# A change to a kernel

A Trainium2 kernel in Tile. Each change is traced through the code before it is run; then its result is given, and at the end why.

## The inputs

From the reference program:

~~~python
D_MODEL = 2048
BATCH = 1
SEQ = 256
DEPTH = 1
HEAD_DIM = 128
GDN_HEADS = 8
MOBA_HEADS = 8
GDN_WIDTH = GDN_HEADS * HEAD_DIM
MOBA_WIDTH = MOBA_HEADS * HEAD_DIM
MIX_WIDTH = GDN_WIDTH + MOBA_WIDTH
CONV_WIDTH = 4
GDN_CHUNK = 64
MOBA_BLOCK = 256
MOBA_TOPK = 3
MOBA_Q_CHUNK = 32
N_GROUPS = 4
EXPERTS_PER_GROUP = 8
N_EXPERTS = N_GROUPS * EXPERTS_PER_GROUP
TOPK_IN_GROUP = 2
D_EXPERT = 512
EXPERT_ROW_BLOCK = 128
RMS_EPS = 1e-6
NEG_INF = -1e30
IN_SPLITS = (GDN_WIDTH, GDN_WIDTH, GDN_WIDTH, GDN_WIDTH, GDN_HEADS, GDN_HEADS, MOBA_WIDTH, MOBA_WIDTH, MOBA_WIDTH)
IN_PROJ_WIDTH = 4 * GDN_WIDTH + 2 * GDN_HEADS + 3 * MOBA_WIDTH
kernel_name = 'hybrid_gdn_moba_hier_moe_block'
_drawn_inputs = setup_inputs
def setup_inputs(seed: int = 0) -> dict:
    key = jax.random.key(seed)
    ks = jax.random.split(key, 20)
    f32 = jnp.float32
    def nrm(k, shape, scale):
        return jax.random.normal(k, shape, f32) * scale
    x = nrm(ks[0], (BATCH, SEQ, D_MODEL), 1.0)
    norm_mix_w = 1.0 + nrm(ks[1], (DEPTH, D_MODEL), 0.02)
    w_in = nrm(ks[2], (DEPTH, D_MODEL, IN_PROJ_WIDTH), D_MODEL ** -0.5)
    gdn_conv_w = nrm(ks[3], (DEPTH, CONV_WIDTH, 3 * GDN_WIDTH), CONV_WIDTH ** -0.5)
    gdn_A_log = jnp.log(jax.random.uniform(ks[4], (DEPTH, GDN_HEADS), f32, 1.0, 16.0))
    dt = jnp.exp(jax.random.uniform(ks[5], (DEPTH, GDN_HEADS), f32, float(np.log(1e-3)), float(np.log(1e-1))))
    gdn_dt_bias = dt + jnp.log(-jnp.expm1(-dt))
    gdn_out_norm_w = 1.0 + nrm(ks[6], (DEPTH, HEAD_DIM), 0.02)
    moba_out_norm_w = 1.0 + nrm(ks[7], (DEPTH, HEAD_DIM), 0.02)
    w_out = nrm(ks[8], (DEPTH, MIX_WIDTH, D_MODEL), MIX_WIDTH ** -0.5)
    norm_ffn_w = 1.0 + nrm(ks[9], (DEPTH, D_MODEL), 0.02)
    w_router_group = nrm(ks[10], (DEPTH, D_MODEL, N_GROUPS), D_MODEL ** -0.5)
    b_router_group = nrm(ks[11], (DEPTH, N_GROUPS), 0.01)
    w_router_expert = nrm(ks[12], (DEPTH, D_MODEL, N_EXPERTS), D_MODEL ** -0.5)
    b_router_expert = nrm(ks[13], (DEPTH, N_EXPERTS), 0.01)
    w_expert_gate = nrm(ks[14], (DEPTH, N_EXPERTS, D_MODEL, D_EXPERT), D_MODEL ** -0.5)
    w_expert_up = nrm(ks[15], (DEPTH, N_EXPERTS, D_MODEL, D_EXPERT), D_MODEL ** -0.5)
    w_expert_down = nrm(ks[16], (DEPTH, N_EXPERTS, D_EXPERT, D_MODEL), D_EXPERT ** -0.5)
    norm_final_w = 1.0 + nrm(ks[17], (D_MODEL,), 0.02)
    return {'x': x, 'norm_mix_w': norm_mix_w, 'w_in': w_in, 'gdn_conv_w': gdn_conv_w,
            'gdn_A_log': gdn_A_log, 'gdn_dt_bias': gdn_dt_bias, 'gdn_out_norm_w': gdn_out_norm_w,
            'moba_out_norm_w': moba_out_norm_w, 'w_out': w_out, 'norm_ffn_w': norm_ffn_w,
            'w_router_group': w_router_group, 'b_router_group': b_router_group,
            'w_router_expert': w_router_expert, 'b_router_expert': b_router_expert,
            'w_expert_gate': w_expert_gate, 'w_expert_up': w_expert_up,
            'w_expert_down': w_expert_down, 'norm_final_w': norm_final_w}
def setup_inputs(seed=0):
    import zlib
    import numpy as np
    out = dict(_drawn_inputs(seed))
    spreads = {}
    factors = {'gdn_out_norm_w': 3.711,
     'b_router_group': 23.316,
     'norm_final_w': 7.977,
     'moba_out_norm_w': 3.942,
     'norm_ffn_w': 2.849,
     'b_router_expert': 8.0}
    for name, (base, spread) in spreads.items():
        noise = np.random.default_rng([zlib.crc32(name.encode()), seed]).standard_normal(out[name].shape)
        drawn = base * np.exp(spread * noise) if base else spread * noise
        out[name] = jnp.asarray(drawn.astype(out[name].dtype))
    for name, factor in factors.items():
        out[name] = (out[name] * factor).astype(out[name].dtype)
    return out
~~~

## The kernel

This version passes the check below. Parts that the changes do not touch are left out, as marked.

~~~python
import itertools
from contextlib import ExitStack
import concourse.bass as bass
import concourse.tile as tile
from concourse import mybir
from concourse._compat import with_exitstack
F32 = mybir.dt.float32
F32R = mybir.dt.float32r
BF = mybir.dt.bfloat16
I32 = mybir.dt.int32
AF = mybir.ActivationFunctionType
OP = mybir.AluOpType
AX = mybir.AxisListType
PSUM = bass.MemoryType.PSUM
DRAM = bass.MemoryType.DRAM
D = 2048
T = 256
HD = 128
NK = D // 128
NE = 32
EB, NATB = 8, 3
FE = 512
SL = 64
EPS = 1e-6
BIG = 1e30
NX, NA = 2, 5
FIRST = "x" * NX + "a" * NA + "mrm"
ROUND = "x" * NX + "a" * NA + "mm"
NQ = NE // 4
PFI, PF0 = 3, 1
# ... lines 31 to 38 stand in the diff
@with_exitstack
def tile_block(ctx, tc, x, norm_mix_w, w_in, conv_w, A_log, dt_bias, gonw, monw, w_out, nfw,
               w_rg, b_rg, w_re, b_re, w_g, w_u, w_d, nfinal, out, dbg=None):
    nc = tc.nc
    def dump(name, ap):
        if dbg is not None and name in dbg:
            nc.sync.dma_start(dbg[name], ap)
    pool = ctx.enter_context
    cst = pool(tc.tile_pool(name="cst", bufs=1))
    xp = pool(tc.tile_pool(name="xp", bufs=1))
    pp = pool(tc.tile_pool(name="pp", bufs=1, space=PSUM))
    drp = pool(tc.tile_pool(name="drp", bufs=1, space=DRAM))
    wxm = pool(tc.tile_pool(name="wxm", bufs=1, reuse_waits="tile"))
    rawp = pool(tc.tile_pool(name="rawp", bufs=1, reuse_waits="tile"))
    keep = pool(tc.tile_pool(name="keep", bufs=1, reuse_waits="tile"))
    lstk = ExitStack()
    late = lstk.enter_context(tc.tile_pool(name="late", bufs=1))
    ring = lstk.enter_context(tc.tile_pool(name="ring", bufs=1))
    xtp = pool(tc.tile_pool(name="xtp", bufs=1, side="right", reuse_waits="tile"))
    pre = ExitStack()
    prc = pre.enter_context(tc.tile_pool(name="prc", bufs=1, side="right"))
    order = ExitStack()
    order.enter_context(tc.manual_schedule())
    def ps_proj(name):
        return pp.tile([128, 512], F32, name=name, tag="pj", bufs=4)
    def ps_tmp(name):
        return pp.tile([128, 512], F32, name=name, tag="pt", bufs=4)
    xs = xp.tile([128, 2, D], F32, name="xs")
    xv = x.rearrange("o (b p) d -> (o p) b d", p=128)
    def load_x(c0, n):
        for b in range(2):
            nc.sync.dma_start(xs[:, b, c0:c0 + n], xv[:, b, c0:c0 + n])
    rn = xp.tile([16, 128], F32, name="rn")
    nc.sync.dma_start(rn, norm_mix_w.rearrange("o (c p) -> (o c) p", p=128))
    load_x(0, 512)
    di = prc.tile([128, 128], I32, name="di")
    nc.gpsimd.iota(di, pattern=[[1, 128]], base=0, channel_multiplier=-1)
    ident = cst.tile([128, 128], F32, name="ident")
    nc.vector.tensor_scalar(ident, di, 0.0, None, op0=OP.is_equal)
    mhalf = cst.tile([128, 16], F32, name="mhalf")
    nc.vector.memset(mhalf, -0.5)
    halves_ = prc.tile([128, 2, 8], F32, name="halves")
    nc.vector.memset(halves_[:, 0], 0.5)
    nc.vector.memset(halves_[:, 1], -0.5)
    ones1 = prc.tile([128, 1], F32, name="ones1")
    nc.vector.memset(ones1, 1.0)
    nc.scalar.copy(ones1, mhalf[:, 0:1])
    nc.vector.memset(ones1, 1.0)
    nfe = cst.tile([128, 16], F32, name="nfe")
    colw = prc.tile([128, 114], F32, name="colw")
    nfr = prc.tile([128, 16], F32, name="nfr")
    cw = lambda tap, c: colw[:, tap * 24 + c:tap * 24 + c + 1]
    nmc = lambda k: colw[:, 98 + k:99 + k]
    gocol = colw[:, 96:97]
    mocol = colw[:, 97:98]
    xhl = [[xtp.tile([128, NK // 2, T], F32R, name="xt" + c, tag="xw", bufs=2 * NX) for _ in range(2)] for c in "hl"]
    xh, xl = ([t[k // 8][:, k % 8] for k in range(NK)] for t in xhl)
    work = pre.enter_context(tc.tile_pool(name="work", bufs=1, side="right"))
    def wt(name, shape, tag=None, bufs=2, dt=F32):
        return work.tile(shape, dt, name=name, tag=tag or name, bufs=bufs)
    r0 = wt("r0", [128, 128], "E", EB)
    nc.gpsimd.dma_start(r0[0:96], conv_w.rearrange("o t (c p) -> (o t c) p", p=128))
# ... lines 101 to 126 left out
    def norm_steps():
# ... lines 128 to 137 left out
        nc.vector.tensor_scalar(rr, rr, 1.0 / D, EPS, op0=OP.mult, op1=OP.add)
# ... lines 139 to 142 left out
        for b in range(2):
            nc.vector.tensor_scalar(dg[:, b], ident, rr[:, b:b + 1], None, op0=OP.mult)
        for _ in range(3):
            yield
        pR = ps_tmp("pR")
        nc.tensor.matmul(pR[:, 0:256], dg[:, 2], dg[:, 0:2].rearrange("p b t -> p (b t)"), start=True, stop=True)
        nc.scalar.copy(R, pR[:, 0:256])
    def x_step(k):
        pt = ps_tmp("px")
        for b in range(2):
            nc.tensor.transpose(pt[:, b * 128:(b + 1) * 128], xs[:, b, k * 128:(k + 1) * 128], ident)
        nc.scalar.activation(xh[k], pt[:, 0:256], AF.Copy, scale=nmc(k))
# ... lines 155 to 163 left out
    def load(n):
        kind, hf = chunks[n // 16]
        src = w_out if kind == "wo" else w_in
        c0, k0 = base[kind] + hf * 512, n % 16
# ... lines 168 to 170 left out
        v = src[0, k0 * 128:(k0 + 2) * 128, c0:c0 + 512].rearrange("(k p) c -> p k c", p=128)
# ... lines 172 to 212 left out
    def push(gen, delay=0, tail=False):
        tasks.append([clock[0] + delay, gen, tail])
# ... lines 215 to 231 left out
    iot = cst.tile([128, SL], F32, name="iot")
# ... lines 233 to 240 left out
    pba = ps_tmp("pba")
    fold = prc.tile([32, 16], F32, name="fold")
    def more_consts():
        nc.gpsimd.iota(iot, pattern=[[1, SL]], base=1, channel_multiplier=0, allow_small_or_imprecise_dtypes=True)
# ... lines 245 to 275 left out
    def decay_task():
        bas = wt("bas", [32, T], "s2", 4)
        nc.scalar.copy(bas, pba[0:32, 0:256])
        nc.vector.tensor_add(fold, ident[0:32, 0:16], ident[0:32, 16:32])
        yield 2
        pz = ps_tmp("pzz")
# ... lines 282 to 291 left out
        nc.scalar.activation(sa, sa, AF.Exp, scale=-1.0)
# ... lines 293 to 295 left out
        nc.vector.tensor_scalar(sc[:, :, 0:8], sa[:, :, 0:8], 1.0, None, op0=OP.add)
# ... lines 297 to 299 left out
        nc.vector.tensor_scalar(sb, sa, 2.0, None, op0=OP.add)
# ... lines 301 to 304 left out
        for n in (17, 15, 13, 11):
            nc.vector.scalar_tensor_tensor(sc, sc, 1.0 / n, sb, op0=OP.add, op1=OP.mult)
        yield 2
        for n in (9, 7, 5, 3):
            nc.vector.scalar_tensor_tensor(sc, sc, 1.0 / n, sb, op0=OP.add, op1=OP.mult)
        nc.vector.scalar_tensor_tensor(sc, sc, 1.0, sa, op0=OP.add, op1=OP.mult)
        nc.vector.tensor_scalar(zz, zz, 0.0, None, op0=OP.max)
        nc.vector.scalar_tensor_tensor(sp, sc, 2.0, zz, op0=OP.mult, op1=OP.add)
# ... lines 313 to 316 left out
        pg = ps_tmp("pg")
# ... lines 318 to 320 left out
        rows = prc.tile([128, 2, 8, 2], F32, name="rows")
        nc.vector.tensor_copy(rows[:, 1], pg[:, 0:16].rearrange("p (b h) -> p h b", b=2))
        nc.vector.tensor_sub(rows[:, 0], rows[:, 1], sp[:, :, 0:8].rearrange("p b h -> p h b"))
# ... lines 324 to 326 left out
        pr = ps_tmp("pr")
        nc.tensor.transpose(pr[:32, 0:128], rows.rearrange("p a h b -> p (a h b)"), ident)
# ... lines 329 to 334 left out
    def decay(hf):
# ... lines 336 to 350 left out
        for H in heads:
# ... lines 352 to 355 left out
            decayed.add(H)
# ... lines 357 to 360 left out
    def conv_silu(pb, c0, dst):
        for hp in (0, 2):
            q = [quarter(pb, hp + i) for i in range(2)]
            cc = [wt("cc", [128, 2, T], "E", EB) for _ in range(2)]
            ss_, ts = [c[:, 0] for c in cc], [c[:, 1] for c in cc]
            for i in range(2):
                nc.vector.tensor_mul(ss_[i], q[i], R)
                nc.vector.scalar_tensor_tensor(ts[i], q[i], cw(3, c0 + hp + i), R, op0=OP.mult, op1=OP.mult)
            yield 2
            for tap in (2, 1, 0):
                s = 3 - tap
                for i in range(2):
                    nc.vector.scalar_tensor_tensor(ts[i][:, s:T], ss_[i][:, 0:T - s], cw(tap, c0 + hp + i), ts[i][:, s:T],
                                                   op0=OP.mult, op1=OP.add)
            yield 2
            for i in range(2):
                nc.scalar.activation(dst(hp + i), ts[i], AF.Silu)
# ... lines 378 to 381 left out
    def qk_task(hf, la, pb):
        c0 = base["gk"] if la == 0 else base["gq"]
# ... lines 384 to 388 left out
        yield from conv_silu(pb, c0 // 128 + 4 * hf, dst)
        for h in range(4):
            s2 = wt("s2", [128, T], "s2", 4)
            nc.scalar.activation(s2, kq[4 * hf + h][:, la], AF.Square)
            sqs.append(s2)
            if h % 2:
                yield 2
        if la == 0:
            pss[hf] = ps_tmp("pss")
# ... lines 398 to 406 left out
        nc.vector.tensor_scalar(rk[:, 0], psv[:, 0], EPS, None, op0=OP.add)
        nc.vector.tensor_scalar(rk[:, 1], psv[:, 1], EPS, float(HD), op0=OP.add, op1=OP.mult)
# ... lines 409 to 413 left out
        scaled.add(hf)
        yield 1
        for h in range(6):
            if h < 4:
# ... lines 418 to 421 left out
                p0 = ps_tmp("pA0")
# ... lines 423 to 425 left out
                p1 = ps_tmp("pA1")
# ... lines 427 to 433 left out
        side.append(inverse(hf))
# ... lines 435 to 441 left out
    def inverse(hf):
# ... lines 443 to 447 left out
        for _ in range(6):
            yield
        nc.vector.memset(UB.rearrange("p j k -> p (j k)")[:, 0:1024:33], -1.0)
        for j in range(30, -1, -1):
# ... lines 452 to 455 left out
            nc.vector.tensor_reduce(YB[:, :, j:j + 1], pr, axis=AX.X, op=OP.add, negate=True)
            yield
        for _ in range(6):
# ... lines 459 to 472 left out
    def blocks(t, off, rows):
        return bass.AP(tensor=t.tensor, offset=t.offset + off, ap=[[BS // 4, 32], [128, rows], [1, 32]])
    def v_task(hf, pb):
        vs = {}
        def dst(h):
            vs[h] = wt("vT", [128, T], "s2", 4)
            return vs[h]
# ... lines 480 to 482 left out
        for h in range(4):
            H = 4 * hf + h
            pv = ps_tmp("pv")
            bv[H] = wt("bv", [128, 2, 128], "bv", 5)
            for b in range(2):
                nc.tensor.transpose(pv[:, b * 128:(b + 1) * 128], vs[h][:, b * 128:(b + 1) * 128], ident)
            for b in range(2):
                nc.scalar.activation(bv[H][:, b], pv[:, b * 128:(b + 1) * 128], AF.Copy, scale=bq[hf][:, 0, h, b:b + 1])
            yield 1
    def z_evac(hf, pb):
        z = wt("zs", [128, 2, 512], "nat", NATB)
        for b in range(2):
            nc.scalar.activation(z[:, b], pb[b], AF.Silu, scale=rr[:, b:b + 1])
        for h in range(4):
            zs[4 * hf + h] = z[:, :, h * 128:(h + 1) * 128]
    def out_head(og, h, wcol):
        pt = ps_tmp("pto")
        for b in range(2):
            nc.tensor.transpose(pt[:, b * 128:(b + 1) * 128], og[:, b], ident)
        mh, ml = mx["h", h // 8][:, h % 8], mx["l", h // 8][:, h % 8]
        nc.scalar.activation(mh, pt[:, 0:256], AF.Copy, scale=wcol)
# ... lines 504 to 506 left out
    def head_task(H):
# ... lines 508 to 512 left out
        for n in (32, 64):
            pz = ps_tmp("pz")
# ... lines 515 to 526 left out
            py = ps_tmp("py")
            pyv = py[:, 0:256].rearrange("p (b t) -> p b t", b=2)
# ... lines 529 to 532 left out
            if n == 32:
# ... lines 534 to 537 left out
                nc.scalar.activation(y[c, 1, :, a], pyv[c, :, 0:n], AF.Copy, scale=-1.0)
# ... lines 539 to 542 left out
        pu = ps_tmp("pu")
# ... lines 544 to 546 left out
        pu = ps_tmp("pu")
# ... lines 548 to 550 left out
        pu = ps_tmp("pu")
# ... lines 552 to 554 left out
        po = ps_tmp("po")
# ... lines 556 to 561 left out
        for b in range(2):
            nc.scalar.activation(og[:, b], po[:, b * 128:(b + 1) * 128], AF.Square, scale=rq[:, b:b + 1],
                                 accum_out=so[:, b:b + 1])
        yield 1
        nc.vector.tensor_scalar(so, so, 1.0 / HD, EPS, op0=OP.mult, op1=OP.add)
# ... lines 567 to 578 left out
    scale = HD ** -0.5
# ... lines 580 to 588 left out
    def att_task(hf):
        halves = ((0, slice(0, 128)), (1, slice(128, 384)))
        mxs = {}
        for h in range(6):
            if h < 4:
                H = 4 * hf + h
                k_, q_ = kq[8 + H][:, 0], kq[8 + H][:, 1]
                ps = ps_tmp("psc")
# ... lines 597 to 600 left out
                nc.vector.scalar_tensor_tensor(s, NEGD, -(2.0 ** -(H + 1)) / scale, ps[:, 0:384],
                                               op0=OP.mult, op1=OP.add)
                m = wt("mx", [128, 2], "so", 6)
                for b, sl in halves:
                    nc.vector.reduce_max(m[:, b:b + 1], s[:, sl], axis=AX.X)
                nc.vector.tensor_scalar(m, m, -scale, None, op0=OP.mult)
                mxs[h] = m
            if 1 <= h < 5:
# ... lines 609 to 611 left out
                for b, sl in halves:
                    nc.scalar.activation(s[:, sl], s[:, sl], AF.Exp, bias=mxs[h - 1][:, b:b + 1], scale=scale,
                                         accum_out=rs[H][:, b:b + 1])
            if h >= 2:
                H = 4 * hf + h - 2
                pt = ps_tmp("ptp")
                for c in range(3):
                    nc.tensor.transpose(pt[:, c * 128:(c + 1) * 128], PT[H][:, 0, c * 128:(c + 1) * 128], ident)
# ... lines 620 to 627 left out
    def mv_evac(hf, pb):
        mvv[hf] = wt("mv", [128, 2, 512], "nat", NATB)
        for b in range(2):
            nc.scalar.activation(mvv[hf][:, b], pb[b], AF.Copy, scale=rr[:, b:b + 1])
    def pv_task(hf, gap):
        pos, ogs, sos = {}, {}, {}
        for h in range(8):
            if h < 4:
# ... lines 636 to 638 left out
                po = ps_tmp("pmo")
# ... lines 640 to 647 left out
                for b in range(2):
                    nc.scalar.activation(og[:, b], po[:, b * 128:(b + 1) * 128], AF.Square, scale=rs[H][:, b:b + 1],
                                         accum_out=so[:, b:b + 1])
                pos[h], ogs[h], sos[h] = po, og, so
            if 1 <= h < 5:
                so = sos[h - 1]
                nc.vector.tensor_scalar(so, so, 1.0 / HD, EPS, op0=OP.mult, op1=OP.add)
# ... lines 655 to 665 left out
    def keep_warm(n):
        pw = ps_tmp("pw")
        for _ in range(n):
            nc.tensor.matmul(pw[:, 0:128], ident, ident, start=True, stop=True)
    pc = ps_tmp("pc")
    nc.tensor.transpose(pc[:, 0:16], rn, ident[:16, :16])
    nc.vector.tensor_copy(colw[:, 98:114], pc[:, 0:16])
    def column_steps():
        pc = ps_tmp("pc")
        nc.tensor.transpose(pc[:, 0:98], r0[:98], ident[:98, :98])
        nc.tensor.transpose(pc[:, 128:144], r1, ident[:16, :16])
# ... lines 677 to 693 left out
    for n in range(16 * 14):
        kind, hf = chunks[n // 16]
        k = n % 16
        if k == 0:
            pb = [ps_proj("pj0"), ps_proj("pj1")]
# ... lines 699 to 743 left out
    prt = ps_tmp("prt")
    prv = prt[:, 0:72].rearrange("p (b n) -> p b n", b=2)
    def transpose_x2(k, pt):
        for b in range(2):
            nc.tensor.transpose(pt[:, b * 128:(b + 1) * 128], xs[:, b, k * 128:(k + 1) * 128], ident)
# ... lines 749 to 753 left out
    def last_columns(pb):
        xt = [ring.tile([128, 512], F32, name="xt4", tag="hi", bufs=SPB) for _ in range(2)]
        for b, c0, n in ((0, 0, 512), (1, 0, 256), (1, 256, 256)):
            sl = slice(1536 + c0, 1536 + c0 + n)
            nc.vector.tensor_add(xs[:, b, sl], xs[:, b, sl], pb[b][:, c0:c0 + n])
        sl = slice(1536, 2048)
        nc.scalar.activation(pb[0], xs[:, 0, sl], AF.Square, accum_out=s2p[:, 0, 3:4])
        nc.vector.scalar_tensor_tensor(pb[1], xs[:, 1, sl], 1.0, xs[:, 1, sl], op0=OP.mult, op1=OP.mult,
                                       accum_out=s2p[:, 1, 3:4])
        pt = [ps_tmp("px2") for _ in range(2)]
        for b in range(2):
            for k in range(4):
                f0 = 1536 + k * 128
                nc.tensor.transpose(pt[b][:, k * 128:(k + 1) * 128], xs[:, b, f0:f0 + 128], ident)
# ... lines 768 to 772 left out
    def residual(c, pb):
        n = 512
        for c0 in range(c * 512, (c + 1) * 512, n):
            for b in range(2):
                nc.vector.tensor_add(xs[:, b, c0:c0 + n], xs[:, b, c0:c0 + n], pb[b][:, c0 - c * 512:c0 - c * 512 + n])
        for b in range(2):
            nc.scalar.activation(pb[b], xs[:, b, c * 512:(c + 1) * 512], AF.Square, accum_out=s2p[:, b, c:c + 1])
    def router_task(c):
        xts = {}
        for k in range(4 * c, 4 * c + 6):
            if k < 4 * c + 4:
                pt = transpose_x2(k, ps_tmp("px2"))
                xts[k] = late.tile([128, T], F32, name="xt", bufs=3)
                if k % 2:
                    nc.scalar.copy(xts[k], pt[:, 0:256])
                else:
                    nc.vector.tensor_copy(xts[k], pt[:, 0:256])
            if k > 4 * c + 1:
                route(k - 2, xts[k - 2])
            yield 1
    def kind_from(n):
        return itertools.islice(itertools.chain(FIRST, itertools.cycle(ROUND)), n, None)
    wx, ready, used = {"x": [], "e": []}, [], [0]
    def raw_tiles(n):
        return [rawp.tile([128, 2, 512], F32, name="acc", tag="raw", bufs=RAWB) for _ in range(n)]
    def next_kind():
        used[0] += 1
        return next(kind_from(used[0] - 1))
    def wslot(kind):
        if kind == "r":
            return raw_tiles(4)
        if kind == "x":
            if len(wx["x"]) < 2 * NX:
                ts = [xtp.tile([128, 2048], F32, name="wx", tag="xw", bufs=2 * NX) for _ in range(2)]
            else:
                ts = wx["x"][-2 * NX:][:2]
            wx["x"] += ts
        elif kind == "a":
            if len(wx["e"]) < NA:
                ts = [wx["a"].tile([128, 4096], F32, name="we", tag="we", bufs=NA)]
            else:
                ts = wx["e"][-NA:][:1]
            wx["e"] += ts
        else:
            ts = [wxm.tile([128, 4096], F32, name="wm", tag="wm", bufs=2)]
        return [t.rearrange("p (k c) -> p k c", c=512) for t in ts]
    def fetch(srcs):
        ks = [next_kind() for _ in srcs]
        m = 2 if len(FIRST) < used[0] <= len(FIRST) + 4 else 1
        yield ks[0]
        a, b = [wslot(k) for k in ks]
        if len(a) == len(b) == 2:
            a, b = [a[0], b[0]], [a[1], b[1]]
        steps = []
        for j, (ts, src) in enumerate(zip((a, b), srcs)):
            p = 8 // (m * len(ts))
            for i in range(m * len(ts)):
                first = 2 if "r" in ks and ks[j] != "r" else i / (m * len(ts))
                steps.append((first, j, ts[i // m][:, i % m * p:(i % m + 1) * p], src[:, i * p:(i + 1) * p]))
        for i, (_, j, t, v) in enumerate(sorted(steps, key=lambda s: s[:2])):
            if i:
                yield ks[j]
            nc.sync.dma_start(t, v)
        yield [[ts[i * len(ts) // 8][:, i % (8 // len(ts))] for i in range(8)] for ts in (a, b)]
    def quad_loads(g):
        es = range(4 * g, 4 * g + 4)
        for half in range(2):
            for w in (w_g, w_u):
# ... lines 841 to 867 stand in the diff
        if asked[0] is None:
            gen[0] += 1
            gen[1] = quad_loads(gen[0])
            next(gen[1])
        t = next(gen[1])
        while t is not None and not isinstance(t, str):
            ready.append(t)
            t = next(gen[1], None)
        asked[0] = t
    def weights():
        while not ready:
            load_step()
        return ready.pop(0)
    def pieces(name, shape):
        return [keep.tile(shape, F32R, name=name + c, tag="p" + c, bufs=SPB // 3) for c in "hl"]
    def parts(half, h, later=False):
        src = xs[:, :, half * 1024:(half + 1) * 1024].rearrange("p b (i k) -> p b k i", k=8)[:, :, 2 * h:2 * h + 2]
        hi, lo = pieces("x", [128, 2, 2, 128])
        nc.scalar.copy(hi, src)
        low = lambda: nc.vector.tensor_sub(lo, src, hi.bitcast(F32))
        if later:
            return hi, lo, low
        low()
        return hi, lo
    due, first_parts = 0, []
    for n in range(16 * 14, NT):
        _, c = chunks[n // 16]
        if n % 16 == 0:
            pb = [ps_proj("pj0"), ps_proj("pj1")]
        stream(n)
        unit_N(pb, n, mx["h", n % 16 // 8][:, n % 8], mx["l", n % 16 // 8][:, n % 8])
        tick(3)
        if n % 16 == 15:
            if c < 3:
                residual(c, pb)
                push(router_task(c), 2, True)
            else:
                while tasks:
                    tick(8)
                nc.vector.reduce_sum(r2a, s2p[:, :, 0:3], axis=AX.X)
                nc.vector.tensor_scalar(r2a, r2a, 1.0 / D, EPS, op0=OP.mult, op1=OP.add)
                last_columns(pb)
        if "a" not in wx and all(t[2] for t in tasks):
            pre.close()
            wx["a"] = pool(tc.tile_pool(name="wxa", bufs=1, side="right", reuse_waits="tile"))
        else:
            may = {"x": n >= 16 * 14 + PF0, "a": "a" in wx, "m": n >= NT - 7, "r": False}
            if may[asked[0]] and n >= due:
                due = max(due, n - 4) + (PFI if asked[0] == "x" else 2 * PFI)
                load_step()
        if n in (NT - 5, NT - 2):
            first_parts.append(parts(0, len(first_parts), n == NT - 2))
    dump("x2", xs)
    lstk.close()
    ep = pool(tc.tile_pool(name="ep", bufs=1, reuse_waits="tile"))
    st = lambda n, shape, dt=F32: ep.tile(shape, dt, name=n)
    def one_hots(g):
        oh = ep.tile([128, 2, 4, SL], F32R, name="oh", bufs=1)
        for b in range(2):
            nc.vector.tensor_tensor(oh[:, b], iot[:, None, :].to_broadcast([128, 4, SL]),
                                    slot[:, b, 4 * g:4 * g + 4, None].to_broadcast([128, 4, SL]), op=OP.is_equal)
        return oh
    def to_hidden(ph, k0):
        hT = ep.tile([128, 2, 4 * SL], F32, name="hT", bufs=HT)
        nc.vector.tensor_tensor(hT, ph.rearrange("p (k s) -> p k s", k=2),
                                nfe[:, k0:k0 + 2, None].to_broadcast([128, 2, 4 * SL]), op=OP.mult)
        return hT
    def gather(oh, half, h, xp=None):
        ph = ps_tmp("ph")
        hi, lo = xp or parts(half, h)
        for w in (hi, lo):
            for b in range(2):
                for i in range(2):
                    nc.tensor.matmul(ph[:, i * 256:(i + 1) * 256], w[:, b, i],
                                     oh[:, b].rearrange("p e s -> p (e s)"), start=(w is hi and i + b == 0),
                                     stop=(w is lo and b == 1), skip_group_check=True)
        return to_hidden(ph, 8 * half + 2 * h)
    def hidden(pgu, half, hT, h, pr, ws):
        for i in range(2):
            kk = 2 * h + i
            for j in range(2):
                c0 = (2 * pr + j) * SL
                nc.tensor.matmul(pgu[j * SL:(j + 1) * SL], hT[:, i, c0:c0 + SL], ws[j][kk],
                                 start=(half + kk == 0), stop=(half == 1 and kk == 7))
    def banks():
        return [[ps_proj("pgate"), ps_proj("pup")] for _ in range(2)]
    def first_part():
        oh, pgu = one_hots(0), banks()
        first_parts[1][2]()
        first_parts[1] = first_parts[1][:2]
        ws = weights()
        hTs = [gather(oh, 0, h, first_parts[h]) for h in range(2)]
        more = [parts(0, h) for h in range(2, 4)]
        for h in range(4):
            if h == 2:
                hTs += [gather(oh, 0, i, more[i - 2]) for i in range(2, 4)]
            hidden(pgu[0][0], 0, hTs[h], h, 0, ws)
# ... lines 965 to 967 left out
    nc.vector.scalar_tensor_tensor(r2, s2p[:, :, 3], 1.0 / D, r2a, op0=OP.mult, op1=OP.add)
    nc.gpsimd.tensor_tensor(r2, r2, mhalf[:, 0:2], op=OP.pow)
    lg = st("lg", [128, 2, 36])
    for b in range(2):
        nc.vector.scalar_tensor_tensor(lg[:, b], prv[:, b], r2[:, b:b + 1], brow, op0=OP.mult, op1=OP.add)
# ... lines 973 to 978 left out
    def first_max(src, shape, mx, oh, one):
        idx = dsc[:, 32 - shape[-1]:32]
        idx = (idx[:, None, :] if len(shape) == 3 else idx[:, None, None, :]).to_broadcast(shape)
        nc.vector.reduce_max(mx, src, axis=AX.X)
        yield
        nc.vector.tensor_tensor(oh, src, mx.to_broadcast(shape), op=OP.is_equal)
# ... lines 985 to 992 left out
    for _ in first_max(el, E8, m1, o1, eone):
        next(groups, None)
    nc.vector.scalar_tensor_tensor(em, o1, -BIG, el, op0=OP.mult, op1=OP.add)
# ... lines 996 to 998 left out
    pq, pn = ps_tmp("pq"), ps_tmp("pn")
# ... lines 1000 to 1011 left out
    for _ in second:
# ... lines 1013 to 1016 left out
    slot = st("slot", [128, 2, 32])
    nc.vector.scalar_tensor_tensor(slot, pq[:, 0:64].rearrange("p (b e) -> p b e", b=2), 1.0, Mb,
                                   op0=OP.add, op1=OP.mult)
# ... lines 1020 to 1032 left out
    nc.vector.tensor_scalar(w1, w2, 1.0, None, op0=OP.add)
# ... lines 1034 to 1041 left out
    nc.vector.scalar_tensor_tensor(key, pn[:, 0:32], float(SL), dsc, op0=OP.is_gt, op1=OP.mult)
# ... lines 1043 to 1051 left out
    nc.vector.scalar_tensor_tensor(GO, slot, SL + 0.5, GM, op0=OP.is_gt, op1=OP.mult)
# ... lines 1053 to 1056 left out
    def overflow(n, noh):
        room = [wslot(next_kind())[0][:, 0:4] for _ in range(2)]
        with tc.For_i(0, n, 1):
            nc.vector.tensor_copy(noh, noh)
# ... lines 1061 to 1071 left out
            nc.vector.tensor_scalar(ei, cur[0:1], -1.0, 32.0, op0=OP.mult, op1=OP.add)
            e = nc.sync.value_load(ei, min_val=0, max_val=NE - 1)
            pgu = [[ps_proj(f"ovg{b}"), ps_proj(f"ovu{b}")] for b in range(2)]
            for q in range(4):
# ... lines 1076 to 1079 left out
                for h in range(2):
                    ph = ps_tmp("ph")
                    for kk in range(2):
                        for b in range(2):
                            nc.tensor.transpose(ph[:, kk * 256 + b * 128:kk * 256 + (b + 1) * 128],
                                                xs[:, b, tile_of(4 * q + 2 * h + kk)], ident)
# ... lines 1086 to 1092 left out
            hgT = []
            for b in range(2):
                hg = ep.tile([128, 512], F32, name="hg")
                nc.scalar.activation(hg, pgu[b][0], AF.Silu, scale=r2[:, b:b + 1])
                nc.vector.scalar_tensor_tensor(hg, pgu[b][1], r2[:, b:b + 1], hg, op0=OP.mult, op1=OP.mult)
                pht = ps_tmp("pht")
                for f in range(4):
                    nc.tensor.transpose(pht[:, f * 128:(f + 1) * 128], hg[:, f * 128:(f + 1) * 128], ident)
                hgT.append(ep.tile([128, 4, 128], F32, name="hgT", bufs=2))
                nc.scalar.copy(hgT[b].rearrange("p f s -> p (f s)"), pht)
            for c in range(4):
                wt = room[c % 2]
                nc.sync.dma_start(wt, w_d[0, bass.ds(e, 1), :, c * 512:(c + 1) * 512]
                                  .rearrange("o (f p) c -> (o p) f c", p=128))
                for b in range(2):
                    py = ps_tmp("ovy")
                    for f in range(4):
                        nc.tensor.matmul(py, hgT[b][:, f], wt[:, f], start=(f == 0), stop=(f == 3))
                    nc.vector.scalar_tensor_tensor(acc(b, c * 512), py, go[:, b:b + 1], acc(b, c * 512),
                                                   op0=OP.mult, op1=OP.add)
    def acc(b, c0, n=512):
        return wx["acc"][2 * b + c0 // 1024][:, c0 // 512 % 2, c0 % 512:c0 % 512 + n]
    def quad(g, last):
        oh, hTs, pgu = start.pop()
        pgu = pgu or banks()
        GT, sl = [], []
        for half in range(2):
            nxt = []
            for i in range(2):
                for pr in range(2):
                    if (g, half, i, pr) == (0, 0, 0, 0):
                        continue
                    ws = weights()
                    for h in range(4):
                        hidden(pgu[pr][i], half, hTs[h], h, pr, ws)
                        if i + pr == 2 and half == 0:
                            nxt.append(gather(oh, 1, h))
            hTs = nxt
            if half == 0:
                for pr in range(2):
                    pgt = ps_tmp("pgt")
                    ohp = [oh[:, b, 2 * pr:2 * pr + 2].rearrange("p e s -> p (e s)").bitcast(F32) for b in range(2)]
                    for b in range(2):
                        nc.tensor.matmul(pgt[:, 256:289], ohp[b], GMr[:, b], start=(b == 0), stop=(b == 1),
                                         skip_group_check=True)
                    for b in range(2):
                        nc.tensor.transpose(pgt[:, b * 128:(b + 1) * 128], ohp[b], ident)
                    GT.append(ep.tile([128, 2, 128], F32R, name="GT", bufs=2))
                    nc.scalar.copy(GT[pr].rearrange("p b t -> p (b t)"), pgt[:, 0:256])
                    sl.append(ep.tile([128, 2], F32, name="sl", bufs=4))
                    nc.vector.tensor_copy(sl[pr][:, 0:1], pgt[:, 288:289])
                    for j in range(2):
                        e = 4 * g + 2 * pr + j
                        ps = slice(j * SL, (j + 1) * SL)
                        nc.vector.tensor_copy(sl[pr][ps, 1:2], pgt[ps, 256 + e:257 + e])
        hgT = []
        for pr in range(2):
            hg = ep.tile([128, 512], F32, name="hg")
            nc.scalar.activation(hg, pgu[pr][0], AF.Silu, scale=sl[pr][:, 0:1])
            nc.vector.scalar_tensor_tensor(hg, pgu[pr][1], sl[pr][:, 0:1], hg, op0=OP.mult, op1=OP.mult)
            pht = ps_tmp("pht")
# ... lines 1154 to 1163 stand in the diff
            wx["acc"] = raw_tiles(4)
        def split_y(pr, n, py):
            yh, yl = (t[:, 0:n] for t in pieces("y", [128, 512]))
            nc.scalar.activation(yh, py[:, 0:n], AF.Copy, scale=sl[pr][:, 1:2])
            nc.vector.scalar_tensor_tensor(yl, py[:, 0:n], sl[pr][:, 1:2], yh.bitcast(F32), op0=OP.mult, op1=OP.subtract)
            return yh, yl
        def combine(pr, c0, n, ys, then=None):
            for b in range(2):
                pc = ps_tmp("pcm")
                for i, y in enumerate(ys):
                    m = GT[pr][:, b]
                    nc.tensor.matmul(pc[:, 0:n], m if len(ys) == 2 else m.bitcast(F32), y, start=(i == 0),
                                     stop=(i == len(ys) - 1))
# ... lines 1177 to 1183 stand in the diff
                    ws = weights()
                for c in range(4):
# ... lines 1186 to 1196 stand in the diff
            nc.gpsimd.dma_start(fnb[c][0:1], nfinal[c * 512:(c + 1) * 512].rearrange("(o d) -> o d", o=1))
# ... lines 1198 to 1212 stand in the diff
            else:
                nc.scalar.activation(pc[:, 0:n], acc(b, c0, n), AF.Square, accum_out=sf[:, b, i:i + 1])
                if c0 == late_cols[-1]:
                    nc.vector.scalar_tensor_tensor(pre_, sf[:, :, i - 1], 1.0 / D, pre_, op0=OP.mult, op1=OP.add)
# ... lines 1217 to 1247 stand in the diff
            nc.vector.scalar_tensor_tensor(rf[:, b:b + 1], sf[:, b, len(sums) - 1:], 1.0 / D, pre_[:, b:b + 1],
                                           op0=OP.mult, op1=OP.add)
            nc.gpsimd.tensor_tensor(rf[:, b:b + 1], rf[:, b:b + 1], mhalf[:, 0:1], op=OP.pow)
        nc.vector.tensor_mul(acc(0, 1024), acc(0, 1024), fn(1024, 512))
        for b, blocks_ in ((0, ((0,), (1,), (2, 3))), (1, ((0, 1), (2, 3)))):
            for qs in blocks_:
                for q in qs:
                    a = acc(b, q * 512)
                    if q == 3 or (b, q) == (1, 2):
                        nc.vector.scalar_tensor_tensor(a, a, rf[:, b:b + 1], fn(q * 512, 512), op0=OP.mult, op1=OP.mult)
                    elif q == 0:
                        nc.vector.tensor_scalar(a, a, rf[:, b:b + 1], None, op0=OP.mult)
                    else:
                        nc.scalar.activation(a, a, AF.Copy, scale=rf[:, b:b + 1])
                n = 512 * len(qs)
# ... lines 1263 to 1285 stand in the diff
_OUTS = [((1, 256, 2048), 'float32')]
def kernel(**inputs):
    import numpy as _np
    import concourse.bacc as _bacc
    import concourse.tile as _tile
    from concourse import mybir as _mybir
    from concourse.bass_utils import run_bass_kernel_spmd as _run
    nc = _bacc.Bacc("TRN2", target_bir_lowering=False, num_devices=1)
    arrays, args = {}, []
    for name in _INS:
        a = _np.ascontiguousarray(inputs[name])
        arrays[f"in_{name}_dram"] = a
        args.append(nc.dram_tensor(f"in_{name}_dram", a.shape, _mybir.dt.from_np(a.dtype), kind="ExternalInput").ap())
    for i, (shape, dtype) in enumerate(_OUTS):
        dt = _mybir.dt.from_np(_np.dtype(dtype))
        args.append(nc.dram_tensor(f"out_{i}_dram", shape, dt, kind="ExternalOutput").ap())
    with _tile.TileContext(nc) as tc:
        tile_block(tc, *args)
    r = _run(nc, [arrays], core_ids=[0])
    got = tuple(r.results[0][f"out_{i}_dram"] for i in range(len(_OUTS)))
    return got[0]
~~~

## The check

Each version is built for the chip and then run in the instruction-level simulator with its race detector on. The run must end, and the outputs must be finite and agree with the reference within bounds. A version can fail by a data race, a semaphore race, a deadlock, NaN or inf, wrong values, a read of memory that it has not written, or a refusal by the build. The simulator fills memory that was never written with NaN and refuses most reads of bytes that still belong to an earlier tile. Tile gives a tile its slot at its first write; tiles of one tag take their slots in the order in which the code first writes them, while other ready work may be reordered; a deadlock over slots is found when the kernel is built.

## Change 1, to the kernel above

~~~diff
--- before.py
+++ after.py
@@ -31,8 +31,7 @@
 XA, XB = 2, 4
 WARM = (7, 2, 2)
 HT = 4
-LASTS = ((0, 0, 512), (1, 0, 512), (0, 512, 512), (1, 512, 512), (0, 1024, 512), (1, 1024, 512), (0, 1536, 512),
-         (1, 1536, 256), (1, 1792, 256))
+LASTS = ((0, 1024), (1024, 512), (1536, 256), (1792, 256))
 BS = 128 * 128 + 128
 def bcast_rows(ap, offset, n, parts=128):
     return bass.AP(tensor=ap.tensor, offset=ap.offset + offset, ap=[[0, parts], [1, n]])
@@ -841,27 +840,25 @@
                 for es2 in (es[:2], es[2:]):
                     yield from fetch([w[0, e, half * 1024:(half + 1) * 1024, :].rearrange("(p k) c -> p k c", k=8)
                                       for e in es2])
-        if g == NQ - 1:
-            rooms = {}
-            for pr, c0, n in LASTS:
-                if c0 % 1024 == 0:
-                    ks = [next_kind() for _ in range(2)]
-                    yield ks[0]
-                    rooms[pr] = [wslot(k) for k in ks]
-                vs = [[t.rearrange("p k c -> p (k c)").rearrange("p (f c) -> p f c", c=1024)[:, :, c0 % 1024:c0 % 1024 + n]
-                       for t in ts] for ts in rooms[pr]]
-                rows = [[v[f // (4 // len(v))][:, f % (4 // len(v)):][:, 0:2] for f in (0, 2)] for v in vs]
-                for i in range(2):
-                    for j in range(2):
-                        src = w_d[0, es[2 * pr + j], i * 256:(i + 1) * 256, c0:c0 + n]
-                        nc.sync.dma_start(rows[j][i], src.rearrange("(f p) c -> p f c", p=128))
-                yield [[r[f // 2][:, f % 2] for f in range(4)] for r in rows]
-            return
-        for es2 in (es[:2], es[2:]):
+        for es2 in (es[:2], es[2:])[:1 if g == NQ - 1 else 2]:
             for half in range(2):
                 yield from fetch([w_d[0, e, half * 256:(half + 1) * 256, :]
                                   .rearrange("(p k) c -> p k c", k=2).rearrange("p k (i c) -> p (k i) c", c=512)
                                   for e in es2])
+        if g == NQ - 1:
+            for c0, n in LASTS:
+                if c0 % 1024 == 0:
+                    ks = [next_kind() for _ in range(2)]
+                    yield ks[0]
+                    rooms = [wslot(k) for k in ks]
+                vs = [[t.rearrange("p k c -> p (k c)").rearrange("p (f c) -> p f c", c=1024)[:, :, c0 % 1024:c0 % 1024 + n]
+                       for t in ts] for ts in rooms]
+                rows = [[v[f // (4 // len(v))][:, f % (4 // len(v)):][:, 0:2] for f in (0, 2)] for v in vs]
+                for i in range(2):
+                    for j in range(2):
+                        src = w_d[0, es[2 + j], i * 256:(i + 1) * 256, c0:c0 + n]
+                        nc.sync.dma_start(rows[j][i], src.rearrange("(f p) c -> p f c", p=128))
+                yield [[r[f // 2][:, f % 2] for f in range(4)] for r in rows]
     gen = [0, quad_loads(0)]
     asked = [next(gen[1])]
     def load_step():
@@ -1154,10 +1151,10 @@
             for f in range(4):
                 f0 = f // 2 * 256 + f % 2
                 nc.tensor.transpose(pht[:, f * 128:(f + 1) * 128],
-                                    hg[:, f * 128:f * 128 + 128] if last else hg[:, f0:f0 + 255:2], ident)
+                                    hg[:, f * 128:f * 128 + 128] if last and pr else hg[:, f0:f0 + 255:2], ident)
             hgT.append(ep.tile([128, 4, 128], F32, name="hgT", bufs=2))
             nc.scalar.copy(hgT[pr].rearrange("p f s -> p (f s)"), pht)
-        if not last and g < NQ - 2:
+        if not last:
             noh = one_hots(g + 1)
             nhT = [gather(noh, 0, h) for h in range(4)]
         if g == 0:
@@ -1177,7 +1174,7 @@
                 nc.vector.tensor_add(acc(b, c0, n), acc(b, c0, n) if g + pr else xs[:, b, c0:c0 + n], pc[:, 0:n])
                 if then:
                     then(b, c0, n, pc)
-        for pr in range(0 if last else 2):
+        def down(pr):
             py = [ps_proj(f"py{c}") for c in range(4)]
             for f in range(4):
                 if f % 2 == 0:
@@ -1186,11 +1183,13 @@
                     for j in range(2):
                         nc.tensor.matmul(py[c][j * SL:(j + 1) * SL], hgT[pr][:, f, j * SL:(j + 1) * SL],
                                          ws[j][f % 2 * 4 + c], start=(f == 0), stop=(f == 3))
-            for c in range(4):
-                combine(pr, c * 512, 512, split_y(pr, 512, py[c]))
+            return py
         if not last:
-            if g < NQ - 2:
-                start.append((noh, nhT, None))
+            for pr in range(2):
+                py = down(pr)
+                for c in range(4):
+                    combine(pr, c * 512, 512, split_y(pr, 512, py[c]))
+            start.append((noh, nhT, None))
             return
         fnb = [ep.tile([128, 512], F32, name="fnb", tag="hT", bufs=HT) for _ in range(4)]
         for c in range(4):
@@ -1198,15 +1197,14 @@
             nc.gpsimd.partition_broadcast(fnb[c], fnb[c][0:1], channels=128)
         fixed = ExitStack()
         fixed.enter_context(tc.manual_schedule())
-        parts_ = [(pr, c0 + o, min(n, 512), o) for pr, c0, n in LASTS for o in range(0, n, 512)]
-        sums = [p for p in parts_ if p[0]]
+        sums = [(c0 + o, min(n, 512), o) for c0, n in LASTS for o in range(0, n, 512)]
         sf = cst.tile([128, 2, len(sums)], F32, name="sf")
         rf = cst.tile([128, 2], F32, name="rf")
         pre_ = cst.tile([128, 2], F32, name="pre_")
         fn = lambda c0, n: fnb[c0 // 512][:, c0 % 512:c0 % 512 + n]
-        late_cols = [p[1] for p in sums[-2:]]
+        late_cols = [p[0] for p in sums[-2:]]
         def norm_part(b, c0, n, pc):
-            i = [p[1] for p in sums].index(c0)
+            i = [p[0] for p in sums].index(c0)
             if b and c0 == late_cols[-1]:
                 nc.vector.scalar_tensor_tensor(pc[:, 0:n], acc(b, c0, n), 1.0, acc(b, c0, n), op0=OP.mult, op1=OP.mult,
                                                accum_out=sf[:, b, i:i + 1])
@@ -1217,31 +1215,51 @@
             if c0 not in late_cols:
                 if c0 < 1024:
                     muls.append((acc(b, c0, n), fn(c0, n)))
-        held, muls = None, []
-        for pr, c0, n, o in parts_:
-            old = len(muls)
+        muls, pys, yss, blk = [], {}, {}, [None]
+        def products(i):
+            c0, n, o = sums[i]
             if o == 0:
-                ws = weights()
-            py = ps_proj("pyl")
+                blk[0] = weights()
+            pys[i] = ps_proj("pyl") if i else ps_tmp("pyl")
             for f in range(4):
                 for j in range(2):
-                    nc.tensor.matmul(py[j * SL:(j + 1) * SL, 0:n], hgT[pr][:, f, j * SL:(j + 1) * SL], ws[j][f][:, o:o + n],
-                                     start=(f == 0), stop=(f == 3))
+                    nc.tensor.matmul(pys[i][j * SL:(j + 1) * SL, 0:n], hgT[1][:, f, j * SL:(j + 1) * SL],
+                                     blk[0][j][f][:, o:o + n], start=(f == 0), stop=(f == 3))
+        def rows(i):
+            c0, n, _ = sums[i]
             if c0 == late_cols[-1]:
                 y = ep.tile([128, 512], F32, name="hg")[:, 0:n]
-                nc.scalar.activation(y, py[:, 0:n], AF.Copy, scale=sl[pr][:, 1:2])
-                ys = (y,)
+                nc.scalar.activation(y, pys[i][:, 0:n], AF.Copy, scale=sl[1][:, 1:2])
+                yss[i] = (y,)
                 nc.vector.reduce_sum(pre_, sf[:, :, 0:len(sums) - 2], axis=AX.X)
                 nc.vector.tensor_scalar(pre_, pre_, 1.0 / D, EPS, op0=OP.mult, op1=OP.add)
             else:
-                ys = split_y(pr, n, py)
-            if held:
-                combine(*held)
+                yss[i] = split_y(1, n, pys[i])
+        def add(i):
+            old = len(muls)
+            combine(1, *sums[i][:2], yss[i], norm_part)
             for _ in range(old):
                 a, f = muls.pop(0)
                 nc.vector.tensor_mul(a, a, f)
-            held = (pr, c0, n, ys, norm_part if pr else None)
-        combine(*held)
+        py = down(0)
+        for i in range(2):
+            products(i)
+            ys = [split_y(0, 512, py[c]) for c in (2 * i, 2 * i + 1)]
+            for c in range(2):
+                combine(0, (2 * i + c) * 512, 512, ys[c])
+        rows(0)
+        products(2)
+        rows(1)
+        add(0)
+        rows(2)
+        products(3)
+        add(1)
+        add(2)
+        rows(3)
+        products(4)
+        rows(4)
+        add(3)
+        add(4)
         assert not muls
         ov_ = out.rearrange("o (b p) d -> (o p) b d", p=128)
         for b in range(2):
@@ -1263,23 +1281,21 @@
                 a = wx["acc"][2 * b + qs[0] // 2].rearrange("p k c -> p (k c)")[:, qs[0] % 2 * 512:qs[0] % 2 * 512 + n]
                 nc.sync.dma_start(ov_[:, b, qs[0] * 512:qs[0] * 512 + n], a)
         fixed.close()
-    def last_quad(noh):
-        start.append((noh, [gather(noh, 0, h) for h in range(4)], None))
-        quad(NQ - 1, True)
     for g in range(NQ - 1):
         quad(g, False)
-    noh = one_hots(NQ - 1)
+    noh = start[0][0]
     n = nc.values_load(novi, min_val=0, max_val=7)
     seen = used[0], len(wx["x"]), list(gen), len(wx["e"])
     with tc.If(n < 1) as some:
-        last_quad(noh)
+        quad(NQ - 1, True)
     with some.Else():
         used[0], gen[:] = seen[0], seen[2]
         del wx["x"][seen[1]:]
         del wx["e"][seen[3]:]
         overflow(n, noh)
         asked[0] = None
-        last_quad(noh)
+        start.append((noh, [gather(noh, 0, h) for h in range(4)], None))
+        quad(NQ - 1, True)
 _INS = ['x', 'norm_mix_w', 'w_in', 'gdn_conv_w', 'gdn_A_log', 'gdn_dt_bias', 'gdn_out_norm_w', 'moba_out_norm_w',
         'w_out', 'norm_ffn_w', 'w_router_group', 'b_router_group', 'w_router_expert', 'b_router_expert',
         'w_expert_gate', 'w_expert_up', 'w_expert_down', 'norm_final_w']
~~~

### Trace

**Step 1. The hunks in order.**
- `LASTS`: now 4 entries `(c0, n)`, for the second expert pair only.
- `quad_loads`: the last quad fetches `w_d` for `es[:2]` in the ordinary layout, then the `LASTS` blocks for `es[2:]`. Tags `xw`, `we`, `wm`.
- `pht` transposes: the contiguous form only for `last and pr`. `noh`/`nhT` are now built in every non-last quad (tags `oh`, `hT`).
- `down(pr)`: the old loop as a function with 4 banks of `pj`. Non-last quads call it and always append to `start`.
- Tail: `sums`, `late_cols`, `products`, `rows`, `add` and a hand-written order. `pys[0]` comes from tag `pt`.
- End: `noh = start[0][0]`. The If takes the ready gather; the Else gathers again.

**Step 2. Weight slots.** A normal quad makes 8 gate/up fetches and 4 down fetches of two kinds, 24 in all. The old last quad took 16 + 4·2 = 24. The new one takes 16 + 2·2 + 2·2 = 24. It starts at 7·24 = 168, and (168−10) mod 9 = 5. After 16 more the position is 3, so the down kinds are `aa`, `aa`, `mm`, `xx`. The two `m` tiles fit `bufs=2`. In the Else, overflow takes two kinds first, so the down kinds become `aa`, `mm`, `xx`, `aa`. No block overlays another that is still unread in trace order.

**Step 3. Blocks made and taken.** The generator gives 8 + 2 + 4 = 14 lists. Takers: 8 `hidden` rounds, 2 in `down(0)` (f = 0, 2), and `products` at i = 0, 2, 3, 4, where `o == 0`. That is 14, so `ready` is empty at the end of the If. The 1024, 1536 and 1792 blocks are issued in one `load_step`, because no string is yielded between them. They fill columns 0:512, 512:768 and 768:1024 of one room, which are disjoint. `products(1)` keeps `blk[0]` and slices `512:1024` of the 1024-wide block, as intended.

**Step 4. Row layout.** For pair 0, `fetch` puts row `half*256 + 2p + k` at piece `k*4 + i`, and `down` reads `ws[j][f % 2 * 4 + c]`. `hg[:, f0:f0+255:2]` with `f0 = f//2*256 + f%2` yields the same rows. Pair 1 loads `(f p)`, so row `f*128+p`, and transposes `hg[:, f*128:f*128+128]`. For an `x` room, `v[f//2]` holds two f each; for an `m` room, `v[0]` holds four. Both agree.

**Step 5. PSUM tag `pj`.** `down(0)` takes four banks after the `hg` operations have read `pgu`. Would `products(1)` find a bank? `split_y` of `py[0]` and `py[1]` comes earlier in the trace, and `combine` reads only `yh`, `yl`. So two are free. `products(2)` to `(4)` come after all four have been read, with at most two `pyl` live.

**Step 6. PSUM tag `pt`.** `pys[0]` is written before eight `pcm` tiles and read by `rows(0)` after them. With strict rotation the fourth `pcm` would wait for `rows(0)`, which stands behind it: a deadlock. Are slots strictly rotated? `prt = ps_tmp("prt")` lives on the same four-slot tag through the later `px2` tiles and is read at `prv[:, b]` in `lg`. So a long-lived tile leaves the other three circulating. Each `pcm` is finished by its add, and three slots suffice.

**Step 7. Tag `ph`/`pl` pieces.** Their count is `SPB // 3`; the definition of `SPB` is left out. `first_parts` already holds two pairs together. Live pairs in the new tail: two in each `ys` list, all combined before the next list; then rows 0 and 1; `add(0)`, then 1 and 2; `add(1)`, `add(2)`, then row 3. The fifth uses `hg`. The maximum is two, so demand does not rise above what exists.

**Step 8. Accumulation and norm order.** All four `combine(0, …)` come before any `combine(1, …)`, so the squares see complete columns. `sums` is (0,512,0), (512,512,512), (1024,512,0), (1536,256,0), (1792,256,0); `late_cols` = [1536, 1792]. `rows(4)` reduces `sf[:, :, 0:3]`, and adds 0, 1, 2 precede it. `add(3)` writes `sf[..., 3]`; then b = 0 of `add(4)` adds it to `pre_`. The last `rf` reads index 4, written by `add(4)`.

**Step 9. `muls`.** `add(0)` appends two. `add(1)` appends two and pops the old two. `add(2)` appends none (1024 is not below 1024) and pops two. `assert not muls` holds. The products on columns 0:1024 come after their squares, and the later column factors are in the printed end.

**Step 10. New operands.** `pys[0]` is a [128, 512] fp32 bank like the rest; its two halves write partitions 0–63 and 64–127. The Trainium skill's PSUM page clears written bits per bank and 32-partition quadrant, so the start of j = 1 does not clear j = 0. ScalarE and VectorE read it, each with one PSUM tensor input, which is legal. `fnb` takes tag `hT` after the second-half `hidden` calls.

**Step 11. One-hots and `start`.** In quad 6 `noh` is first written after the last read of `oh` (the `pgt` transposes), so one `oh` slot is enough. `start` then has one element, so `start[0][0]` is quad 7's one-hot. The If pops it; the Else appends and pops its own. `gen` is restored to index 6 and `asked[0] = None`, so the next `load_step` builds quad 7.

**Step 12. `hT` across the If.** Four `nhT` tiles fill all `HT = 4` slots before the branch. Inside the If, `hidden(…, hTs[h], …)` reads each for the last time at i = pr = 1, then `gather(oh, 1, h)` needs its slot. Can a tile made outside be released inside the branch? If the release had to stand outside, the build would find a deadlock. The language gives a release that depends on all accessors, and those are in the block; no printed line shows a passing outer tile released so. In the Else the old gathers are not read, and the tiles are written afresh, so no stale value is used. This remains the open risk, without a line that proves a fault.

**Step 13. Weighing.** Counts, layouts, norm order, PSUM and piece demand all close. The riskiest new accesses are the early `pys[0]` in tag `pt`, closed by `prt`'s long life, and the `hT` slots carried into the If, where the Else's fresh `gather` closes the value side. Were the latter to fail, it would be a slot deadlock at build. The forecast is a pass.

Verdict before the run: it passes the check (chance of passing: 75 in 100).

### Result

The version deadlocked.

~~~text
DeadlockException: Deadlock detected!
Tile hT_9969 (needed by I-9970, InstTensorTensor from kernel.py::929) is waiting for a slot of tag 'hT' (without tag= or offset=, a tile's tag is its name) of pool 'ep' (bufs=4); all of that tag's slots are held by hT_9646, hT_9661, hT_9676, hT_9691.
Tile pgt_10028 (needed by I-10029, InstMatmult from kernel.py::1133) is waiting for a slot of tag 'pt' of pool 'pp' (bufs=4); all of that tag's slots are held by ph_10013, ph_9956, ph_9975, ph_9994.
If the tiles on a line above must be live at the same time, raise bufs= for their tag or give some of them another tag.
  line 1318, in kernel: with _tile.TileContext(nc) as tc:
~~~

## Trying a fix

Step 12 named it: `hT_9646` to `hT_9691` are likely quad 6's `nhT`, held across the If, so `hT_9969` at line 929 gets no slot. Four stranded `ph` tiles then block `pgt_10028` (line 1133). A repair must make quad 7's first gather inside each branch; the one-hot may stay early.

~~~diff
--- before.py
+++ after.py
@@ -1157,5 +1157,5 @@
         if not last:
             noh = one_hots(g + 1)
-            nhT = [gather(noh, 0, h) for h in range(4)]
+            nhT = [gather(noh, 0, h) for h in range(4)] if g < NQ - 2 else None
         if g == 0:
             wx["acc"] = raw_tiles(4)
@@ -1284,8 +1284,9 @@
     for g in range(NQ - 1):
         quad(g, False)
-    noh = start[0][0]
+    noh = start.pop()[0]
     n = nc.values_load(novi, min_val=0, max_val=7)
     seen = used[0], len(wx["x"]), list(gen), len(wx["e"])
     with tc.If(n < 1) as some:
+        start.append((noh, [gather(noh, 0, h) for h in range(4)], None))
         quad(NQ - 1, True)
     with some.Else():
~~~

No `hT` tile crosses the branch now: each branch creates its four, reads them and reuses their slots for the second half and `fnb`. `start` is empty before each append, and no buffer is added. The early one-hot needs one `oh` slot, as before. The rewritten tail has not yet been run past this deadlock, so its `pt` slot for `pys[0]`, the `SPB // 3` pieces and its values remain the risk; by count they close. Chance of passing: 82 in 100.

The patched version passed the check.

The pass confirms that gathering inside the If removes the deadlock; it was not run on a chip. The patch cures the fault and gives up only the ready `nhT` before the branch; the early one-hot and the new tail stay. "A repair must make quad 7's first gather inside each branch" is too strong: the Else already did so, and more `hT` slots or another tag were not tried. `SPB` is defined in lines left out, so that the `SPB // 3` pieces suffice rests on step 7's count against the two pairs that `first_parts` already holds together, and on the passing run.

## Why change 1 failed

The deciding rule comes from the message and the passing patch together: tiles made before a `tc.If` and read inside it still hold their slots inside the branch, although the last read of `hTs[0]` precedes the first second-half gather. That their release falls outside the If unit is the likely reason. Before the change, `if not last and g < NQ - 2:` and `last_quad(noh)` kept those tiles' making and last reads in one branch.

On a chip. The build stops while the instructions are being ordered, so no program exists and nothing reaches a chip.

The trace in hindsight. Step 12 asked the right question: "Can a tile made outside be released inside the branch?" It said of all accessors that "those are in the block", but the writes of these tiles in `to_hidden` stand in quad 6, before the If. It then let the readers' position stand for the release's position and, with no line closing the doubt, step 13 forecast a pass.

The printed code pointed the other way. The passing kernel excluded exactly this with a guard on `g`, and of the one-hots and gathered tiles only `noh` crossed the If, in a tag from which the last quad takes nothing. Since an If is scheduled as a discrete unit, removing that guard with four live tiles left no spare slot.

For the Else, step 12 says that "the tiles are written afresh", which settles values but not slots: fresh tiles need slots of the same full tag. No run shows the Else's wait on its own. The counts in steps 2, 3 and 9 hold on a recount, and the patched version, which keeps the new tail, passed.

To carry over. When a change moves the making of tiles from inside a `tc.If` branch to before it and the branch still reads them, count their slots as held for the whole branch, and check whether the slots of that tag that remain are enough for the tiles that the branch first writes. A guard that kept the making inside is a sign to do this count.
